# A change to a kernel

A Trainium2 kernel in Tile for eight cores. Each change is traced through the code before it is run; then its result is given, and at the end why.

## The inputs

From the reference program:

~~~python
D_MODEL = 1024
BATCH = 1
SEQ = 128
DEPTH = 1
DEC_BATCH = 1
DEC_SEQ = 512
PAST_LEN = 128
GRID_W = 64
H_A = 8
DK = 64
DV = 64
W_A = H_A * DV
W_B = 512
CONV_W = 3
CHUNK = 64
D_FF = ((8 * D_MODEL // 3 + 255) // 256) * 256
N_IN = 3 * H_A * DK + W_A + 2 * H_A + 2 * H_A + 3 * W_B + 2 * D_MODEL
SPLITS = tuple(np.cumsum([3 * H_A * DK, W_A, 2 * H_A, 2 * H_A, 3 * W_B]).tolist())
EPS = 1e-6
kernel_name = "hybrid_deltanet_shortconv_diffusion_step"
_drawn_inputs = setup_float32
def setup_float32(seed: int = 0) -> dict:
    key = jax.random.key(0)
    ks = jax.random.split(key, 20)
    nrm = lambda k, shape, s: jax.random.normal(k, shape, jnp.float32) * s
    dt = jnp.exp(jax.random.uniform(ks[10], (DEPTH, 2, H_A), jnp.float32,
                                    np.log(1e-3), np.log(1e-1)))
    return {
        "x_prompt": nrm(ks[0], (BATCH, SEQ, D_MODEL), 1.0),
        "x_sample": nrm(ks[1], (DEC_BATCH, DEC_SEQ, D_MODEL), 1.0),
        "state_delta": nrm(ks[2], (DEC_BATCH, DEPTH, 2, H_A, DK, DV), 0.05),
        "c": nrm(ks[3], (DEC_BATCH, D_MODEL), 1.0),
        "c_ctx": nrm(ks[4], (D_MODEL,), 1.0),
        "w_mod": nrm(ks[5], (DEPTH, D_MODEL, 6 * D_MODEL), 0.5 * D_MODEL ** -0.5),
        "b_mod": nrm(ks[6], (DEPTH, 6 * D_MODEL), 0.02),
        "norm_gains": 1.0 + nrm(ks[7], (DEPTH, 4, D_MODEL), 0.02),
        "w_in": nrm(ks[8], (DEPTH, D_MODEL, N_IN), D_MODEL ** -0.5),
        "conv_qkv": nrm(ks[9], (DEPTH, CONV_W, 3 * H_A * DK), CONV_W ** -0.5),
        "a_log": jnp.log(jax.random.uniform(ks[11], (DEPTH, 2, H_A), jnp.float32, 1.0, 16.0)),
        "dt_bias": dt + jnp.log(-jnp.expm1(-dt)),
        "onorm": 1.0 + nrm(ks[12], (DEPTH, DV), 0.02),
        "conv_sc": nrm(ks[13], (DEPTH, CONV_W, W_B), CONV_W ** -0.5),
        "w_branch_a": nrm(ks[14], (DEPTH, W_A, D_MODEL), W_A ** -0.5),
        "w_branch_b": nrm(ks[15], (DEPTH, W_B, D_MODEL), W_B ** -0.5),
        "w_out": nrm(ks[16], (DEPTH, D_MODEL, D_MODEL), D_MODEL ** -0.5),
        "w_ffn_in": nrm(ks[17], (DEPTH, D_MODEL, 2 * D_FF), D_MODEL ** -0.5),
        "w_ffn_out": nrm(ks[18], (DEPTH, D_FF, D_MODEL), D_FF ** -0.5),
    }
def setup_float32(seed=0):
    import zlib
    import numpy as np
    out = dict(_drawn_inputs(seed))
    spreads = {}
    factors = {'state_delta': 8.0, 'onorm': 8.0}
    for name, (base, spread) in spreads.items():
        noise = np.random.default_rng([zlib.crc32(name.encode()), seed]).standard_normal(out[name].shape)
        drawn = base * np.exp(spread * noise) if base else spread * noise
        out[name] = __import__('jax').numpy.asarray(drawn.astype(out[name].dtype))
    for name, factor in factors.items():
        out[name] = (out[name] * factor).astype(out[name].dtype)
    return out
def setup_inputs():
    return {k: jnp.asarray(v).astype(jnp.bfloat16) for k, v in setup_float32(0).items()}
~~~

## The kernel

This version passes the check below. Parts that the changes do not touch are left out, as marked.

~~~python
import numpy as np
import ml_dtypes
import concourse.bass as bass
from contextlib import ExitStack
from concourse import mybir
from concourse.libnrt import PhysicalAddress, get_dma_mask_from_physical, logical_to_physical_core_id
BF = mybir.dt.bfloat16
F32 = mybir.dt.float32
AF = mybir.ActivationFunctionType
OP = mybir.AluOpType
EPS = 1e-6
LEVELS = (1, 2, 4, 8, 16, 32)
SYNC = mybir.DependencyInfo(mybir.DependencyClass.Sync, mybir.DependencyReason.DATA)
def input_shard_spec():
    core = ("core_a", "core_b", "hbm")
    return {
        "a_log": (None, None, core),
        "dt_bias": (None, None, core),
        "conv_sc": (None, None, core),
        "state_delta": (None, None, None, core, None, None),
        "w_ffn_out": (None, "hbm", None),
    }
# ... lines 23 to 41 left out
def kernel(tc, ins, outs):
    nc = tc.nc
    V, A, G, T, SP = nc.vector, nc.scalar, nc.gpsimd, nc.tensor, nc.sync
# ... lines 45 to 47 left out
    NCONST = consts.shape[1]
    cdram = nc.inline_tensor(consts.astype(ml_dtypes.bfloat16))
    es = ExitStack()
    P = es.enter_context(tc.sbuf_pool(name="main", bufs=1))
    PS = es.enter_context(tc.psum_pool(name="ps", bufs=1))
    OV = es.enter_context(tc.sbuf_pool(name="ov", bufs=1))
    E0, W0, F0, C0 = 0, 24576, 24576 + 22528, 24576 + 22528 + 14080
    def ov(shape, dt, name, off):
        return OV.tile(shape, dt, name=name, offset=off)
    def e(i):
        return E0 + 1280 * i
    def f(i):
        return F0 + 1280 * i
    rot = [0]
    def slot(i):
        if i is None:
            i = rot[0] % 8
            rot[0] += 1
        return 2048 * i
    def bank(name, i=None):
        return PS.tile([128, 512], F32, name=name, offset=slot(i))
    def bankb(name, i=None):
        return PS.tile([128, 1024], BF, name=name, offset=slot(i))
    def sb(shape, dt, name, tag=None, bufs=None):
        kw = {"bufs": bufs} if bufs else {}
        if tag:
            kw["tag"] = tag
        return P.tile(shape, dt, name=name, **kw)
    es.enter_context(tc.manual_schedule(engines={mybir.EngineType.Activation, mybir.EngineType.PE}))
    def lnset():
        A.preload_act_table_set("natural_log_exp_and_others")
    def tanhset():
        A.preload_act_table_set("exp_and_others")
    def rsq(out, in_, eps, tmp):
        A.activation(tmp, in_, AF.Ln, bias=eps)
        A.activation(out, tmp, AF.Exp, scale=-0.5)
    hist = []
    def after(x, y):
        tc.add_manual_dep(x.ins, y.ins.name, SYNC, reason="order")
    def ld(out, in_, big=True):
        d = SP.dma_start(out=out, in_=in_)
        if big:
            if len(hist) >= 3:
                tc.add_manual_dep(d.ins, hist[-3].ins.name, SYNC, reason="paced loads")
            hist.append(d)
        return d
    X = [ov([128, 1024], BF, f"xin{i}", E0 + 2048 * i) for i in range(5)]
    CT = sb([128, 8, 2], BF, "ct")
    cin = sb([128, 2, 8], BF, "cin")
    IDN = sb([128, 128], BF, "idn")
    ROWS = sb([80, 128], BF, "rows")
# ... lines 99 to 105 left out
    A.dma_start(out=cin[:, 0, :], in_=ins["c"][0].rearrange("(p k) -> p k", p=128))
    A.dma_start(out=cin[:, 1, :], in_=ins["c_ctx"].rearrange("(p k) -> p k", p=128))
    A.dma_start(out=IDN[:], in_=cdram[:, 0:128])
    pidg = G.partition_id()
    ld(X[4][:], ins["x_prompt"][0], False)
    for i in range(4):
        ld(X[i][:], ins["x_sample"][0, i * 128:(i + 1) * 128, :], False)
    ld(WM1[:], wm[:, :, bass.ds(pid * 256, 256)], False)
    G.dma_start(out=ROWS2[0:3, :].rearrange("t (g p) -> t g p", g=2),
                in_=cq[:, 0:1024].rearrange("t (g n) -> t g n", g=2)[:, :, bass.ds(pidg * 64, 64)])
# ... lines 116 to 120 left out
    WIN = ov([128, 8, 704], BF, "win", W0)
    def ldwin(gs):
        for dst, srcc, n in gs:
            d = ld(WIN[:, :, dst:dst + n], wi[:, :, bass.ds(pid * n + srcc, n)])
            if dst in (128, 192):
                after(d, m1)
# ... lines 127 to 155 left out
    def p2p(arm, to_rank, out_ap, in_ap, s, inc):
        me = rank_of[arm.pa.phys]
        dst = phys[me - me % 8 + to_rank]
        pa = PhysicalAddress.from_phys(dst)
        m = get_dma_mask_from_physical(phys[me], dst)
        n = bin(m).count("1")
        while n > inc:
            m &= m - 1
            n -= 1
        cc.remote_dma(out_ap, in_ap, remote_sem=s, pid=pa.pnc, routing_id=pa.rid, dma_engine_mask=m)
    def to_pair(dst, srct, s):
        for arm in tc.SwitchCoreId([mybir.EngineType.Pool], n=128):
            p2p(arm, (rank_of[arm.pa.phys] % 8) ^ 1, dst, srct, s, 16)
        cc.wait_inc(s, 16, acquire=[dst])
    def to_zero(dst, srct, s):
        for arm in tc.SwitchCoreId([mybir.EngineType.Pool], n=128):
            me = rank_of[arm.pa.phys] % 8
            p2p(arm, 0, dst[:, me], srct, s, 8)
            if me == 0:
                cc.wait_inc(s, 64, acquire=[dst])
    def a2a(dst, srct, s):
        inc = cc.remote_dma_broadcast_einops(dst, srct, remote_sem=s, rearrange="R p S f -> S p R f")
        cc.wait_inc(s, inc, acquire=[dst])
    def gather(dst, srct, s):
        inc = cc.remote_dma_broadcast_einops(dst, srct, remote_sem=s, repeat="R p f -> S p R f")
        cc.wait_inc(s, inc, acquire=[dst])
# ... lines 182 to 191 left out
    def sqtile(i):
        return ov([128, 1024], BF, f"sqx{i}", E0 + 10240 + 2048 * (i % 2))
    def sq_act(i, t, c, j):
        A.activation(t[:, c], X[i][:, c], AF.Square, scale=1.0 / 32, accum_out=ssx[:, j:j + 1])
    def sq_dve(i, t, c, j):
        V.tensor_tensor_reduce(t[:, c], X[i][:, c], X[i][:, c], op0=OP.mult, op1=OP.add, scale=1.0 / 1024, scalar=0.0,
                               accum_out=ssx[:, j:j + 1])
    allc = slice(0, 1024)
    def stats(i):
        rsq(rsx[:, i:i + 1], ssx[:, i:i + 1], epsc[:, 0:1], rsx[:, i:i + 1])
    def xscale(i):
        xn = xns[i] = ov([128, 1024], BF, f"xn{i}", E0 + 14336 + 2048 * (i % 3))
        V.tensor_scalar(xn[:], X[i][:], rsx[:, i:i + 1], None, OP.mult)
    def xtr(i):
        for k in range(8):
            if i < 4:
                o = xtb[k // 2][:, (k % 2) * 512 + i * 128:(k % 2) * 512 + (i + 1) * 128]
            else:
                o = xtcs[k // 4][:, (k % 4) * 128:(k % 4) * 128 + 128]
            T.transpose(o, xns[i][:, k * 128:(k + 1) * 128], IDN[:])
    def keepwarm(rhs, n, w, lhs=IDN):
        warm = bank("warm", 7)
        for _ in range(n):
            T.matmul(warm[:, 0:w], lhs[:], rhs, start=True, stop=True)
    RT = sb([128, 80], F32, "rt")
    RT2 = sb([128, 10], F32, "rt2")
    def gain(i):
        return RT[:, 8 * i:8 * i + 8]
    def rows(src, dst, n):
        pr = bankb("pr", 5)
        T.transpose(pr[:, 0:n], src[0:n, :], IDN[0:n, 0:n])
        V.tensor_copy(dst[:], pr[:, 0:n])
    def modpart(W, nj, bk):
        pm = bank("pm", bk)
        for j in range(nj):
            for k in range(8):
                T.matmul(pm[:, 2 * j:2 * j + 2], W[:, k, j * 128:(j + 1) * 128], CT[:, k, :], start=(k == 0), stop=(k == 7))
        return pm
    def badd(dst, src, c0, n):
        V.tensor_tensor(dst[:], src[:].rearrange("p r (i g) -> p (r i) g", g=2),
                        RT[:, 32 + c0:32 + c0 + n].unsqueeze(2).broadcast_to([128, n, 2]), OP.add)
# ... lines 233 to 249 left out
    keepwarm(om1k[:].unsqueeze(1).broadcast_to([128, 4, 128]), 3, 512, om1k)
    xtr(0)
    keepwarm(om1k[:].unsqueeze(1).broadcast_to([128, 4, 128]), 2, 512, om1k)
    stats(2)
    stats(3)
    pm = modpart(WM1, 2, 7)
    xtr(1)
    m1 = V.tensor_copy(M1src[:], pm[:, 0:4])
    gather(MG1[:], M1src[:], sem[0])
    xscale(2)
    xscale(3)
    xtr(2)
    xtr(3)
    WBA = sb([128, 8, 32], BF, "wba")
    after(ld(WBA[:], wi[:, :, 2048:2080], False), m1)
    DTB = sb([128, 2], BF, "dtb")
    ALG = sb([128, 2], BF, "alg")
    d = SP.dma_start(out=DTB[:], in_=ins["dt_bias"][0].rearrange("d h -> h d").broadcast_to([128, 2]))
    after(d, m1)
    d = SP.dma_start(out=ALG[:], in_=ins["a_log"][0].rearrange("d h -> h d").broadcast_to([128, 2]))
    after(d, m1)
    CM = sb([128, NCONST - 128], BF, "cm")
    ldwin([(128, 1536, 64), (192, 1024, 64)])
    ld(CM[:, 0:1216], cdram[:, 128:1344])
    ldwin([(256, 2080 + 512, 64), (320, 2080 + 1024, 64), (384, 3616, 128), (512, 4640, 128), (640, 2080, 64)])
    ld(CM[:, 1216:], cdram[:, 1344:])
    SSm = [CM[:, 0:128], CM[:, 128:256]]
    TIB = [CM[:, 256:384], CM[:, 384:512]]
    ONB = CM[:, 512:640]
    OB = CM[:, 640:768]
    TIC = CM[:, 768:896].rearrange("p (d t) -> p d t", d=2)
    NEG = [CM[:, 896:960], CM[:, 960:1024]]
    IDC = CM[:, 1024:1088]
    def mask(b, d, transposed):
        i = 1088 + 192 * LEVELS.index(b) + 64 * (d + (1 if transposed else 0))
        return CM[:, i:i + 64].unsqueeze(1).broadcast_to([128, 5, 64])
    SBt = sb([128, 8, 64], BF, "sbt")
    ld(SBt[:, 0, :], ins["state_delta"][0, 0].rearrange("d h k v -> (d h k) v"), False)
    WM2 = ov([128, 8, 512], BF, "wm2", C0)
    for h in range(2):
        ld(WM2[:, 4 * h:4 * h + 4, :], wm[:, 4 * h:4 * h + 4, bass.ds(pid * 512 + 2048, 512)])
    XO = sb([80, 1024], BF, "xo")
    ld(XO[0:64, :], ins["x_sample"][0, bass.ds(pid * 64, 64), :])
    ld(XO[64:80, :], ins["x_prompt"][0, bass.ds(pid * 16, 16), :], False)
    WB = sb([128, 4, 1024], BF, "wb")
    WA = sb([128, 4, 1024], BF, "wa")
    for W, nm in ((WB, "w_branch_b"), (WA, "w_branch_a")):
        for h in range(2):
            ld(W[:, 2 * h:2 * h + 2, :], ins[nm][0].rearrange("(k p) n -> p k n", p=128)[:, 2 * h:2 * h + 2, :])
    WO = sb([128, 8, 1024], BF, "wo")
    for h in range(4):
        ld(WO[:, 2 * h:2 * h + 2, :], ins["w_out"][0].rearrange("(k p) n -> p k n", p=128)[:, 2 * h:2 * h + 2, :])
    WF = sb([128, 8, 2, 1408], BF, "wf")
    wfi = ins["w_ffn_in"][0].rearrange("(k p) (u n) -> p k u n", p=128, u=2)
    held = [(k, u) for k in range(8) for u in range(2)][10:]
    for k in range(8):
        for u in range(2):
            if (k, u) not in held:
                ld(WF[:, k, u], wfi[:, k, u, bass.ds(par * 1408, 1408)])
    mg1 = sb([128, 16, 2], F32, "mg1b")
    badd(mg1, MG1, 0, 16)
    A1 = sb([128, 8, 2], F32, "a1")
    V.scalar_tensor_tensor(A1[:], mg1[:, 8:16, :], 1.0, gain(0).unsqueeze(2).broadcast_to([128, 8, 2]), OP.add, OP.mult)
    rows(ROWS2, RT2, 10)
    HT = ov([128, 8, 640], BF, "ht", W0 + 11264)
    def cev(k, act):
        xc = xtcs[k // 4][:, (k % 4) * 128:(k % 4) * 128 + 128]
        if act:
            A.activation(HT[:, k, 512:640], xc, AF.Identity, scale=A1[:, k, 1:2], bias=mg1[:, k, 1:2])
        else:
            V.tensor_scalar(HT[:, k, 512:640], xc, A1[:, k, 1:2], mg1[:, k, 1:2], OP.mult, OP.add)
    cev(0, True)
    HORD = (4, 0, 6, 1, 7, 2, 5, 3)
    ALAT = (6, 7, 5)
    for k in (4, 0, 1, 2, 3) + ALAT:
        xl = xtb[k // 2][:, (k % 2) * 512:(k % 2) * 512 + 512]
        if k in ALAT:
            A.activation(HT[:, k, 0:512], xl, AF.Identity, scale=A1[:, k, 0:1], bias=mg1[:, k, 0:1])
        else:
            V.tensor_scalar(HT[:, k, 0:512], xl, A1[:, k, 0:1], mg1[:, k, 0:1], OP.mult, OP.add)
    def latmm(o, c0, n, k):
        T.matmul(o[0:n, :], WIN[:, k, c0:c0 + n], HT[:, k, 0:512], start=(k == 0), stop=(k == 7))
    def ctxmm(o, c0, n):
        for k in range(8):
            T.matmul(o[0:n, 0:128], WIN[:, k, c0:c0 + n], HT[:, k, 512:640], start=(k == 0), stop=(k == 7))
    def diag(col, lo, hi, name):
        d = sb([128, 3, hi - lo], BF, name)
        for t in range(3):
            G.tensor_scalar(d[lo:hi, t, :], IDN[lo:hi, lo:hi], RT2[lo:hi, col + t:col + t + 1], None, OP.mult)
        return d
    DQK = diag(0, 0, 128, "dqk")
    DVd = diag(3, 64, 128, "dv")
    def pads(name):
        pl = sb([128, 8, 66], BF, name + "l")
        pc = sb([128, 130], BF, name + "c")
        G.memset(pl[:, :, 0:1], 0.0)
        G.memset(pl[:, :, 65:66], 0.0)
        G.memset(pc[:, 0:1], 0.0)
        G.memset(pc[:, 129:130], 0.0)
        return pl, pc
    def r8(t):
        return t.rearrange("p (r t) -> p r t", r=8)
    def s8(t, a, b):
        return t[:, a:b].rearrange("p (s t) -> p s t", s=8)
    def dc(t, n=5):
        return t.rearrange("p (d c) -> p d c", d=2)
    def bc(t):
        return t.unsqueeze(2).broadcast_to([128, 2, 5])
    def c5(t, d):
        return t[:, 5 * d:5 * d + 5, :]
    def p5(b):
        return b[:, 0:320].rearrange("p (c t) -> p c t", t=64)
    def cht(t):
        return t.rearrange("p (c h t) -> p c h t", h=2, t=64)
    def hs(h):
        return slice(64 * h, 64 * h + 64)
    units = []
    def pfill(n):
        for _ in range(n):
            if units:
                units.pop(0)()
    av = []
    def afill(n):
        for _ in range(n):
            if av:
                av.pop(0)()
    dv = []
    def dfill(n):
        for _ in range(n):
            if dv:
                dv.pop(0)()
    def lat_units(o, c0, n, then=None, drain=True):
        for k in range(8):
            def u(k=k):
                if k == 0 and drain:
                    if drain == True:
                        dfill(len(dv))
                    afill(len(av))
                latmm(o(), c0, n, k)
                if k == 7 and then:
                    then()
            units.append(u)
    def ctx_units(o, c0, n, then=None):
        for q in range(2):
            def u(q=q):
                for k in range(4 * q, 4 * q + 4):
                    T.matmul(o()[0:n, :], WIN[:, k, c0:c0 + n], HT[:, k, 512:640], start=(k == 0), stop=(k == 7))
                if q == 1 and then:
                    then()
            units.append(u)
    def conv_units(D, lo, hi, pl, pc, ol, oc, then=None, drain=True):
        for t in range(3):
            def m(t=t):
                if t == 0 and drain:
                    dfill(len(dv))
                T.matmul(ol()[lo:hi, :], D[lo:hi, t, :], pl[lo:hi, :, t:t + 64], start=(t == 0), stop=(t == 2))
            units.append(m)
        def u():
            for t in range(3):
                T.matmul(oc()[lo:hi, :], D[lo:hi, t, :], pc[lo:hi, t:t + 128], start=(t == 0), stop=(t == 2))
            if then:
                then()
        units.append(u)
    QKl, QKc = pads("qkp")
    VVl, VVc = pads("vvp")
    CXl, CXc = pads("cx")
    WB4 = sb([128, 8, 4], BF, "wb4")
    pv = V.partition_id()
    V.tensor_copy(WB4[:], WBA[:].rearrange("p k (j h) -> p k h j", h=8)[:, :, bass.ds(pv, 1), :].squeeze(2))
    XS = ov([64, 640], BF, "xs", f(9))
    Ev = ov([128, 640], BF, "ev", f(6))
    Sv = ov([128, 640], BF, "sv", f(7))
    VV2 = ov([128, 640], BF, "vv2", f(5))
    EGt = sb([128, 2, 8, 80], BF, "egt")
    bk = {}
    def B(name, i):
        def get():
            if name not in bk:
                bk[name] = bank(name, i)
            return bk[name]
        return get
    pctx = bank("pctx", 5)
    pqA, pqB = bank("pqA", 0), bank("pqB", 1)
    pba = bank("pba", 6)
    def t1_lat():
        dv.append(lambda: V.tensor_copy(VVl[:, :, 1:65], r8(bk["p1"][:])))
    def t1_ctx():
        bk["t1c"] = True
        dv.append(lambda: V.tensor_copy(VVc[:, 1:129], pctx[:, 128:256]))
    def t2_lat():
        dv.append(lambda: V.tensor_copy(XS[:, 0:512], bk["p2"][64:128, :]))
        dv.append(lambda: V.tensor_tensor(CXl[0:64, :, 1:65], r8(bk["p2"][0:64, :]), r8(XS[:, 0:512]), OP.mult))
    def t2_ctx():
        dv.append(lambda: V.tensor_copy(XS[:, 512:640], pctx[64:128, 256:384]))
        dv.append(lambda: V.tensor_tensor(CXc[0:64, 1:129], pctx[0:64, 256:384], XS[:, 512:640], OP.mult))
    def gc_done(j):
        return lambda: av.append(lambda: A.activation(EGt[:, j, :, 64:80], r8(bk["fc"][:, 128 + 128 * j:256 + 128 * j]), AF.Exp, scale=-1.0))
    def ctxs_done():
        gc_done(0)()
        gc_done(1)()
    def gate_done(j, r0, r1):
        L = []
        fl = lambda t: t.rearrange("p r t -> p (r t)")
        def ln():
            L.append(sb([128, 640], F32, "lng", tag="lnt", bufs=2))
            A.activation(L[0][:, 0:80 * (r1 - r0)], fl(EGt[:, j, r0:r1, :]), AF.Ln, bias=1.0)
        def last():
            bk["last"] = A.activation(fl(GTs[j][:, r0:r1, :]), L[0][:, 0:80 * (r1 - r0)], AF.Exp, scale=-1.0)
            if r1 == 8:
                a2a(GTr[j][:], GTs[j][:], sem[(2, 5)[j]])
        def run():
            av.append(lambda: A.activation(EGt[:, j, r0:r1, 0:64], bk[f"g{j}" if r0 == 0 else "g1b"][:, 64 * r0:64 * r1].rearrange("p (r t) -> p r t", t=64),
                                           AF.Exp, scale=-1.0))
            av.append(ln)
            av.append(last)
        return run
    def half_units(o, c0, n, h, then):
        for k in range(8):
            def u(k=k):
                T.matmul(o()[0:n, 256 * h:256 * h + 256], WIN[:, k, c0:c0 + n], HT[:, k, 256 * h:256 * h + 256],
                         start=(k == 0), stop=(k == 7))
                if k == 7:
                    then()
            units.append(u)
    def mod2_units():
        def u(j):
            def run():
                pm = B("pm2", 6)()
                for k in range(8):
                    T.matmul(pm[:, 2 * j:2 * j + 2], WM2[:, k, j * 128:(j + 1) * 128], CT[:, k, :], start=(k == 0), stop=(k == 7))
                if j == 3:
                    V.tensor_copy(M2src[:], pm[:, 0:8])
                    gather(MG2[:], M2src[:], sem[3])
            return run
        units.extend(u(j) for j in range(4))
    def lc(name, lo):
        return lambda: B("fc", 0)()[:, lo:lo + 128]
    lat_units(B("p1", 2), 128, 128, t1_lat)
    ctx_units(lambda: pctx[:, 128:256], 128, 128, t1_ctx)
    ctx_units(lambda: pctx[:, 256:384], 256, 128, t2_ctx)
    conv_units(DVd, 64, 128, VVl, VVc, B("pvl", 3), lambda: pqB[:, 384:512],
               lambda: bk.setdefault("vdone", True), False)
    lat_units(B("p2", 2), 256, 128, t2_lat, False)
    ctx_units(lambda: B("fc", 0)()[:, 0:128], 640, 64)
    ctx_units(lambda: B("fc", 0)()[:, 128:256], 384, 128)
    ctx_units(lambda: B("fc", 0)()[:, 256:384], 512, 128, ctxs_done)
    lat_units(B("g0", 3), 384, 128, gate_done(0, 0, 8), False)
    lat_units(B("bgl", 2), 640, 64)
    for h in range(2):
        half_units(B(("g1", "g1b")[h], (1, 3)[h]), 512, 128, h, gate_done(1, 4 * h, 4 * h + 4))
    mod2_units()
    pds = [bank("pd", 4 - d) for d in range(2)]
    p0 = bank("p0", 7)
    for k in HORD:
        T.matmul(p0[:], WIN[:, k, 0:128], HT[:, k, 0:512], start=(k == HORD[0]), stop=(k == HORD[-1]))
    def bamm(*cs):
        for c in cs:
            for k in range(8):
                T.matmul(pba[:, 4 * c:4 * c + 4], HT[:, k, c * 128:(c + 1) * 128], WB4[:, k, :], start=(k == 0), stop=(k == 7))
    def qkconv(r, o):
        for t in range(3):
            T.matmul(o[:, 0:256], DQK[:, t, :], QKl[:, r:r + 4, t:t + 64], start=(t == 0), stop=(t == 2))
    cev(1, True)
    cev(2, True)
    for k in (4, 5, 6, 7):
        cev(k, False)
    A.copy(QKl[:, 0:4, 1:65], p0[:, 0:256].rearrange("p (r t) -> p r t", t=64))
    V.tensor_copy(QKl[:, 4:8, 1:65], p0[:, 256:512].rearrange("p (r t) -> p r t", t=64))
    cev(3, True)
    bamm(0)
    qkconv(0, pqA)
    for k in (0, 1, 2, 4, 5, 6, 7, 3):
        T.matmul(pctx[:, 0:128], WIN[:, k, 0:128], HT[:, k, 512:640], start=(k == 0), stop=(k == 3))
    V.tensor_copy(QKc[:, 1:129], pctx[:, 0:128])
    qkconv(4, pqB)
    bamm(1)
    for t in range(3):
        T.matmul(pqB[:, 256:384], DQK[:, t, :], QKc[:, t:t + 128], start=(t == 0), stop=(t == 2))
    bamm(2, 3, 4)
    pfill(3)
    for d in range(2):
        T.matmul(pds[d][:, 0:320], IDN[:], NEG[d].unsqueeze(1).broadcast_to([128, 5, 64]), start=True, stop=False)
    HA, HB = slice(0, 256), slice(256, 640)
    XB = sb([128, 2, 10], F32, "xb")
    AX = sb([128, 2, 10], F32, "ax")
    GL = sb([128, 2, 10], F32, "gl")
    NEA = sb([128, 2], F32, "nea")
    Eq = ov([128, 640], BF, "eq", f(1))
    Sq = ov([128, 640], BF, "sq", f(2))
    Lq = sb([128, 640], F32, "lnt", tag="lnt", bufs=2)
    QK2 = ov([128, 640], BF, "qk2", f(0))
    SQ = ov([128, 640], BF, "sqk", f(3))
    RN = ov([128, 640], BF, "rn", f(4))
    KT = sb([128, 5, 64], BF, "kt")
    QT = sb([128, 5, 64], BF, "qt")
    pnA, pgs, pnB = bank("pnA", 7)[:, 0:256], pba[:, 32:64], bank("pnB", 0)[:, 0:384]
    A.activation(NEA[:], ALG[:], AF.Exp)
    A.activation(Eq[:, HA], pqA[:, 0:256], AF.Exp, scale=-1.0)
    A.activation(Lq[:, HA], Eq[:, HA], AF.Ln, bias=1.0)
    A.activation(Sq[:, HA], Lq[:, HA], AF.Exp, scale=-1.0)
    A.activation(Eq[:, HB], pqB[:, 0:384], AF.Exp, scale=-1.0)
    A.activation(Lq[:, HB], Eq[:, HB], AF.Ln, bias=1.0)
    V.tensor_tensor(QK2[:, HA], Sq[:, HA], pqA[:, 0:256], OP.mult)
    V.tensor_tensor(SQ[:, HA], QK2[:, HA], QK2[:, HA], OP.mult)
    abv = pba[:, 0:20].rearrange("p (c t d) -> p t d c", c=5, t=2)
    V.tensor_tensor(dc(XB[:, 0, :]), abv[:, 1], bc(DTB[:]), OP.add)
    V.tensor_copy(dc(AX[:, 1, :]), abv[:, 0])
    V.scalar_tensor_tensor(AX[:, 0, :], XB[:, 0, :], -1.0, XB[:, 0, :], OP.mult, OP.max)
    A.activation(AX[:], AX[:], AF.Exp, scale=-1.0)
    A.activation(AX[:], AX[:], AF.Ln, bias=1.0)
    A.activation(Sq[:, HB], Lq[:, HB], AF.Exp, scale=-1.0)
    V.scalar_tensor_tensor(XB[:, 0, :], XB[:, 0, :], 0.0, AX[:, 0, :], OP.max, OP.add)
    V.tensor_scalar(GL[:, 1, :], AX[:, 1, :], -1.0, None, OP.mult)
    V.scalar_tensor_tensor(dc(GL[:, 0, :]), dc(XB[:, 0, :]), -1.0, bc(NEA[:]), OP.mult, OP.mult)
    GHL = sb([128, 2, 2, 10], BF, "ghl")
    V.tensor_copy(GHL[:, 0], GL[:])
    V.tensor_tensor(GHL[:, 1], GL[:], GHL[:, 0], OP.subtract)
    V.tensor_tensor(QK2[:, HB], Sq[:, HB], pqB[:, 0:384], OP.mult)
    V.tensor_tensor(SQ[:, HB], QK2[:, HB], QK2[:, HB], OP.mult)
    GT = sb([128, 2, 10, 64], BF, "gt")
    for x in range(2):
        (V, G)[x].tensor_tensor(GT[:, x].rearrange("p (d c) t -> p d c t", d=2), TIC.unsqueeze(2).broadcast_to([128, 2, 5, 64]),
                                dc(GHL[:, x, 0, :]).unsqueeze(3).broadcast_to([128, 2, 5, 64]), OP.mult)
    T.matmul(pnA, OB, SQ[:, HA], start=True, stop=True)
    pfill(4)
    for d in range(2):
        for ty, lt in ((0, TIB[d]), (1, SSm[d]), (2, ONB)):
            o = pgs[:, 10 * ty + 5 * d:10 * ty + 5 * d + 5]
            for x in range(2):
                T.matmul(o, lt, GHL[:, x, 0, 5 * d:5 * d + 5], start=(x == 0), stop=(x == 1 and ty != 1))
            if ty == 1:
                for x in range(2):
                    T.matmul(o, IDN[:], GHL[:, x, 1, 5 * d:5 * d + 5], start=False, stop=(x == 1))
    EGS = sb([128, 3, 10], F32, "egs")
    EI = sb([128, 10, 64], F32, "ei")
    BD = ov([128, 10, 64], BF, "bdec", e(18))
    EG = ov([128, 10, 64], BF, "eg", e(0))
    pfill(2)
    T.matmul(pnB, OB, SQ[:, HB], start=True, stop=True)
    for d in range(2):
        for x in range(2):
            T.matmul(pds[d][:, 0:320], IDN[:], GHL[:, x, 1, 5 * d:5 * d + 5].unsqueeze(2).broadcast_to([128, 5, 64]),
                     start=False, stop=False)
    for x in range(2):
        for d in range(2):
            T.matmul(pds[d][:, 0:320], SSm[d], GT[:, x, 5 * d:5 * d + 5, :], start=False, stop=(x == 1))
    LN2 = sb([128, 640], F32, "lnt2", tag="lnt", bufs=2)
    A.activation(LN2[:, HA], pnA, AF.Ln, bias=epsc[:, 2:3])
    A.activation(RN[:, HA], LN2[:, HA], AF.Exp, scale=-0.5)
    A.activation(EGS[:], pgs[:, 0:30].rearrange("p (t g) -> p t g", t=3), AF.Exp)
    A.activation(LN2[:, HB], pnB, AF.Ln, bias=epsc[:, 2:3])
    A.activation(RN[:, HB], LN2[:, HB], AF.Exp, scale=-0.5)
    for d in range(2):
        A.activation(c5(BD, d), p5(pds[d]), AF.Exp)
    for a, b in ((0, 2), (2, 5)):
        if a:
            pfill(1)
            dfill(1)
        for h in range(2):
            V.tensor_tensor(KT[hs(h), a:b], cht(QK2[64:128, :])[:, a:b, h, :], cht(RN[64:128, :])[:, a:b, h, :], OP.mult)
    for h in range(2):
        G.tensor_tensor(QT[hs(h)], cht(QK2[0:64, :])[:, :, h, :], cht(RN[0:64, :])[:, :, h, :], OP.mult)
    pkk = bank("pkk", 6)
    for c in range(5):
        for h in range(2):
            T.matmul(pkk[hs(h), c * 64:c * 64 + 64], KT[hs(h), c, :], KT[hs(h), c, :], start=True, stop=True)
    pkq = bank("pkq", 0)
    U = ov([128, 10, 64], BF, "u", e(14))
    UT = ov([128, 10, 64], BF, "ut", e(15))
    ATK = sb([128, 10, 128], BF, "atk")
    M = ov([128, 10, 64], BF, "m0", e(1))
    N = ov([128, 10, 64], BF, "n0", e(3))
    idb = IDC.unsqueeze(1).broadcast_to([128, 5, 64])
    OF = {b: ov([128, 10, 64], BF, f"of{b}", e({2: 16, 4: 17, 8: 7, 16: 8, 32: 9}[b])) for b in LEVELS[1:]}
    ptk2 = bankb("ptk2", 0)[:, 0:320].rearrange("p (c t) -> p c t", t=64)
    KTOK = sb([128, 5, 64], BF, "ktok")
    for c in range(5):
        for h in range(2):
            T.transpose(ptk2[hs(h), c, :], KT[hs(h), c, :], IDN[hs(h), hs(h)])
    def egm(d):
        pe = bank("pe", 4 - d)
        for x in range(2):
            T.matmul(pe[:, 0:320], ONB, GT[:, x, 5 * d:5 * d + 5, :], start=(x == 0), stop=(x == 1))
        A.activation(c5(EG, d), p5(pe), AF.Exp)
    dfill(1)
    egm(0)
    egm(1)
    pfill(1)
    for d in range(2):
        V.tensor_tensor(c5(U, d), p5(pkk), c5(BD, d), OP.mult)
    for d in range(2):
        V.tensor_tensor(c5(M, d), c5(U, d), mask(1, d, False), OP.mult)
    for d in range(2):
        V.tensor_tensor(c5(M, d), c5(M, d), idb, OP.add)
    for d in range(2):
        pu = bankb("pu", (4, 7)[d])
        for c in range(5):
            for h in range(2):
                T.transpose(pu[hs(h), c * 64:c * 64 + 64], U[hs(h), 5 * d + c, :], IDN[hs(h), hs(h)])
        A.copy(c5(UT, d), p5(pu))
    A.copy(KTOK[:], ptk2)
    pfill(5)
    for d in range(2):
        V.tensor_tensor(c5(OF[2], d), c5(UT, d), mask(2, d, True), OP.mult)
    for d in range(2):
        V.tensor_tensor(c5(N, d), c5(UT, d), mask(1, d, True), OP.mult)
    for d in range(2):
        V.tensor_tensor(c5(N, d), c5(N, d), idb, OP.add)
    dfill(2)
    for b in LEVELS[2:]:
        for d in range(2):
            G.tensor_tensor(c5(OF[b], d), c5(UT, d), mask(b, d, True), OP.mult)
    def mm20(out, lhs, rhs, last=True):
        for c in range(5):
            for h in range(2):
                T.matmul(out[hs(h), c * 64:c * 64 + 64], lhs(h, c), rhs(h, c), start=last, stop=last or c == 4)
    VT = sb([128, 5, 64], BF, "vt")
    KE = ov([128, 10, 64], BF, "ke", e(10))
    ZS = sb([128, 5, 64], BF, "zs")
    ZT = ov([64, 640], BF, "zt", f(1))
    EQ = ov([128, 10, 128], BF, "eq2", e(11))
    Lv = sb([128, 640], F32, "lnt", tag="lnt", bufs=2)
    A.activation(Ev[0:64, 0:512].rearrange("p (r t) -> p r t", t=64), VVl[0:64, :, 1:65], AF.Exp, scale=-1.0)
    A.activation(Ev[0:64, 512:640], VVc[0:64, 1:129], AF.Exp, scale=-1.0)
    for d in range(2):
        e5 = lambda t: t[:, 5 * d:5 * d + 5].unsqueeze(2).broadcast_to([128, 5, 64])
        G.tensor_tensor(c5(KE, d), KTOK[:], e5(EGS[:, 0, :]), OP.mult)
        G.tensor_tensor(ATK[:, 5 * d:5 * d + 5, 64:128], KTOK[:], e5(EGS[:, 1, :]), OP.mult)
    def act2():
        while "vdone" not in bk:
            pfill(1)
        A.activation(Ev[64:128, 0:512], bk["pvl"][64:128, :], AF.Exp, scale=-1.0)
        A.activation(Ev[64:128, 512:640], pqB[64:128, 384:512], AF.Exp, scale=-1.0)
    def act4():
        A.activation(Lv[:], Ev[:], AF.Ln, bias=1.0)
    def act8():
        A.activation(Sv[:], Lv[:], AF.Exp, scale=-1.0)
    def side2():
        for d in range(2):
            V.tensor_tensor(ATK[:, 5 * d:5 * d + 5, 0:64], p5(pkq), c5(BD, d), OP.mult)
    def side4():
        pass
    def side8():
        V.tensor_tensor(VV2[64:128, 0:512], Sv[64:128, 0:512], bk["pvl"][64:128, :], OP.mult)
        V.tensor_tensor(VV2[64:128, 512:640], Sv[64:128, 512:640], pqB[64:128, 384:512], OP.mult)
    def side16():
        ptk = bankb("ptk", 1)
        for c in range(5):
            T.transpose(ptk[:, c * 64:c * 64 + 64], VV2[64:128, c * 128:(c + 1) * 128], IDN[64:128, 64:128])
        V.tensor_copy(VT[:], p5(ptk))
        dfill(len(dv))
        scv(0, True)
        G.tensor_tensor(ZT[:, 0:512].rearrange("p (r t) -> p r t", t=64), Sv[0:64, 0:512].rearrange("p (r t) -> p r t", t=64),
                        VVl[0:64, :, 1:65], OP.mult)
        G.tensor_tensor(ZT[:, 512:640], Sv[0:64, 512:640], VVc[0:64, 1:129], OP.mult)
    def side32():
        for h in range(2):
            G.tensor_scalar(ZS[hs(h)], cht(ZT[:])[:, :, h, :], RT2[0:64, 9:10], None, OP.mult)
    SCV = {}
    def scv(t, lat):
        if not SCV:
            SCV[0] = ov([64, 640], F32, "scv", e(7))
        w = RT2[0:64, 6 + t:7 + t]
        o, i = (r8(SCV[0][:, 0:512]), CXl[0:64, :, t:t + 64]) if lat else (SCV[0][:, 512:640], CXc[0:64, t:t + 128])
        if t:
            V.scalar_tensor_tensor(o, i, w, o, OP.mult, OP.add)
        else:
            V.tensor_scalar(o, i, w, None, OP.mult)
    sides = {2: side2, 4: side4, 8: side8, 16: side16, 32: side32}
    acts = {2: act2, 4: act4, 8: act8, 16: lambda: None, 32: lambda: None}
    for d in range(2):
        G.tensor_tensor(EQ[:, 5 * d:5 * d + 5, 0:64], QT[:], c5(EG, d), OP.mult)
        G.tensor_tensor(EQ[:, 5 * d:5 * d + 5, 64:128], idb, EGS[:, 2, 5 * d:5 * d + 5].unsqueeze(2).broadcast_to([128, 5, 64]), OP.mult)
    for b in LEVELS[1:]:
        x = LEVELS.index(b)
        PP = ov([128, 10, 64], BF, f"pp{b}", e(5 + x % 2))
        M2 = ov([128, 10, 64], BF, f"m{b}", e(1 + x % 2))
        N2 = ov([128, 10, 64], BF, f"n{b}", e(3 + x % 2))
        for d in range(2):
            pp = bank("pp_", (5, 4, 6, 7)[d + 2 * (x % 2)])
            mm20(pp, lambda h, c: OF[b][hs(h), 5 * d + c, :], lambda h, c: M[hs(h), 5 * d + c, :])
            A.copy(c5(PP, d), p5(pp))
        acts[b]()
        afill(2 if b > 8 else 0)
        pfill(2)
        afill(1 if b > 8 else 0)
        for d in range(2):
            pm_ = bank("pm_", (5, 4, 6, 7)[d + 2 * (1 - x % 2)])
            mm20(pm_, lambda h, c: N[hs(h), 5 * d + c, :], lambda h, c: PP[hs(h), 5 * d + c, :])
            V.tensor_tensor(c5(M2, d), p5(pm_), c5(M, d), OP.add)
        if b < 32:
            for d in range(2):
                pn = bank("pn_", (5, 4, 6, 7)[d + 2 * (x % 2)])
                mm20(pn, lambda h, c: PP[hs(h), 5 * d + c, :], lambda h, c: N[hs(h), 5 * d + c, :])
                V.tensor_tensor(c5(N2, d), p5(pn), c5(N, d), OP.add)
        if b == 2:
            for c in range(5):
                for h in range(2):
                    T.matmul(pkq[hs(h), c * 64:c * 64 + 64], KT[hs(h), c, :], QT[hs(h), c, :], start=True, stop=True)
        pfill(2)
        sides[b]()
        dfill(2)
        M, N = M2, N2
    scv(1, True)
    Wt = ov([128, 10, 64], BF, "wt", e(17))
    Ut = sb([128, 10, 64], BF, "utok")
    QA = sb([128, 10, 128], BF, "qa")
    def bterm(o, d, i):
        c, h = i // 2, i % 2
        T.matmul(o[hs(1 - h), :], ATK[hs(h), 5 * d + c, 64:128], Ut[hs(h), 5 * d + c, :], start=True, stop=True)
    def aterm(o, d, i, st):
        c, h = i // 2, i % 2
        T.matmul(o[hs(1 - h), :], QA[hs(h), 5 * d + c, 64:128], st[hs(h), :], start=True, stop=True)
    GS = ((0, 1, 2, 3), (5, 6, 7, 8), (4, 9))
    gsl = [slice(gs[0], gs[-1] + 1, 1 if len(gs) == 4 else 5) for gs in GS]
    def pqm(y):
        pq = bank("pq", (6, 7, 4)[y])
        for x, g in enumerate(GS[y]):
            for h in range(2):
                T.matmul(pq[hs(h), x * 128:x * 128 + 128], Wt[hs(h), g, :], ATK[hs(h), g, :], start=True, stop=True)
        V.tensor_tensor(QA[:, gsl[y], :], EQ[:, gsl[y], :], pq[:, 0:len(GS[y]) * 128].rearrange("p (x f) -> p x f", f=128), OP.subtract)
    def pu2(d):
        o = bank("pu2", (1, 5)[d])
        mm20(o, lambda h, c: M[hs(h), 5 * d + c, :], lambda h, c: VT[hs(h), c, :])
        A.copy(c5(Ut, d), p5(o))
    for d in range(2):
        pw = bank("pw", (5, 4)[d])
        mm20(pw, lambda h, c: M[hs(h), 5 * d + c, :], lambda h, c: KE[hs(h), 5 * d + c, :])
        if d:
            V.tensor_copy(c5(Wt, d), p5(pw))
        else:
            A.copy(c5(Wt, d), p5(pw))
    pu2(0)
    pqm(0)
    pu2(1)
    pqm(1)
    pB = bank("pB", 1)
    BtS = sb([128, 8, 64], F32, "bts")
    for s in range(7):
        bterm(pB[:, s * 64:s * 64 + 64], 0, s)
        bterm(pB[:, s * 64:s * 64 + 64], 1, 7 - s)
    A.copy(BtS[:, 0:7, :], pB[:, 0:448].rearrange("p (s v) -> p s v", v=64))
    pqm(2)
    scv(2, True)
    POS = {1: 0, 2: 1, 4: 2, 0: 3, 3: 4}
    poe = bank("poe", 4)
    def oterm(i, c, h, terms):
        k = POS[c]
        o = poe[hs(h), k * 64:k * 64 + 64] if k < 3 else pol[hs(h), (k - 3) * 64:(k - 3) * 64 + 64]
        for x in range(2):
            T.matmul(o, Ut[hs(h), 5 * x + c, :], ATK[hs(h), 5 * x + c, 0:64], start=(x == 0), stop=False)
        for x, (st, g) in enumerate(terms):
            T.matmul(o, st[hs(h), :], QA[hs(h), g, 0:64], start=False, stop=(x == len(terms) - 1))
    pfill(2)
    todo = {}
    pBc = bank("pBc", 5)
    SC = sb([128, 64], BF, "sc")
    OSQ = sb([128, 320], BF, "osq")
    OZ = sb([128, 5, 64], BF, "oz")
    RO = sb([128, 5, 64], BF, "ro")
    LNO = sb([128, 320], F32, "lno", tag="lnt", bufs=2)
    osv = Os[:].rearrange("p (c h) t -> p c h t", h=2)
    v64 = lambda t: t.rearrange("p (c t) -> p c t", t=64)
    def onorm_in(p, k0, k1):
        n = 64 * (k1 - k0)
        A.activation(OSQ[:, 64 * k0:64 * k1], p[:, 0:n], AF.Square)
        if k0:
            V.tensor_tensor(OZ[:, 0:4:3, :], v64(p[:, 0:128]), ZS[:, 0:4:3, :], OP.mult)
        else:
            V.tensor_tensor(OZ[:, 1:3, :], v64(p[:, 0:128]), ZS[:, 1:3, :], OP.mult)
            V.tensor_tensor(OZ[:, 4, :], p[:, 128:192], ZS[:, 4, :], OP.mult)
    def onorm_mm(pm, k0, k1):
        c = slice(64 * k0, 64 * k1)
        T.matmul(pm[:, c], om64[:], OSQ[:, c], start=True, stop=True)
        rsq(RO[:].rearrange("p c t -> p (c t)")[:, c], pm[:, c], epsc[:, 0:1], LNO[:, c])
    def onorm_out(k0, k1):
        for h in range(2):
            cs, ks = (slice(0, 4, 3), slice(3, 5)) if k0 else (slice(1, 3), slice(0, 2))
            V.tensor_tensor(osv[:, cs, h, 0:64], OZ[hs(h), cs, :], RO[hs(h), ks, :], OP.mult)
            if not k0:
                V.tensor_tensor(Os[:, 4 * h:4 * h + 4, 64:80], OZ[hs(h), 4, :].rearrange("p (s t) -> p s t", t=16),
                                RO[hs(h), 2, :].rearrange("p (s t) -> p s t", t=16), OP.mult)
    for s in range(7):
        pS = bank("pS", (6, 7)[s % 2])
        aterm(pS[:, 0:64], 0, s, SBt[:, s, :])
        aterm(pS[:, 0:64], 1, 7 - s, SBt[:, s, :])
        V.tensor_tensor(SBt[:, s + 1, :], pS[:, 0:64], BtS[:, s, :], OP.add)
        if s > 0:
            afill(1)
        if 1 <= s <= 3:
            scv(s - 1, False)
        if s >= 4:
            if s == 6:
# ... lines 843 to 850 left out
        elif s == 0:
            for r in range(2):
                bterm(pBc[:, r * 64:r * 64 + 64], 0, 8 + r)
                bterm(pBc[:, r * 64:r * 64 + 64], 1, 9 - r)
            A.copy(SC[:], pBc[:, 0:64])
            A.copy(BtS[:, 7, :], pBc[:, 64:128])
        elif s == 2:
            oterm(8, 4, 0, ((SC[:], 9),))
            oterm(9, 4, 1, ((SC[:], 4),))
        pfill(1)
    for i in (7, 0):
        oterm(i, i // 2, i % 2, ((SBt[:, i, :], i // 2), (SBt[:, 7 - i, :], 5 + i // 2)))
    while "bgl" not in bk or len(units) > 20:
        pfill(1)
    V.tensor_tensor(Us[:, :, 64:80], s8(bk["fc"][0:64], 0, 128), s8(SCV[0], 512, 640), OP.mult)
    V.tensor_tensor(Us[:, :, 0:64], s8(bk["bgl"][0:64], 0, 512), s8(SCV[0], 0, 512), OP.mult)
    a2a(Ur[:], Us[:], sem[1])
    onorm_in(pol, 3, 5)
    pfill(2)
    onorm_mm(pmle, 3, 5)
    onorm_out(0, 3)
    onorm_out(3, 5)
    a2a(Or[:], Os[:], sem[4])
    def idle(n):
        warm = bank("warm")
        for _ in range(n):
            T.matmul(warm[:], IDN[:], WO[:, 0, 0:512], start=True, stop=True)
    dfill(len(dv))
    pfill(len(units) - 4)
    def pairup(r, name):
        t = sb([128, 4, 80], BF, name)
        rv = r[:].rearrange("p (k h) t -> p k h t", h=2)
        for h in range(2):
            p = V.tensor_copy(t[hs(h)], rv[:, :, h, :])
        return t, p
    UP, _ = pairup(Ur, "up")
    afill(len(av))
    rot[0] = 6
    def mtile(lhs, rhs, nk, name, jr=((0, 6), (6, 8)), at=(None, None, None)):
        bs = []
        for (a, b), i in zip(jr, at):
            bs.append(bank(name + str(a), i))
            for j in range(a, b):
                for k in range(nk):
                    T.matmul(bs[-1][:, (j - a) * 80:(j - a) * 80 + 80], lhs(k, j), rhs(k), start=(k == 0), stop=(k == nk - 1))
        return bs
    def h4(t, i):
        return t[:, 4 * i:4 * i + 4, :]
    JR = ((0, 6), (6, 8))
    def h6(t, i):
        return t[:, JR[i][0]:JR[i][1], :]
    def b6(bk, i):
        n = JR[i][1] - JR[i][0]
        return bk[:, 0:80 * n].rearrange("p (j t) -> p j t", j=n)
    pfill(2)
    yb = mtile(lambda k, j: WB[:, k, j * 128:(j + 1) * 128], lambda k: UP[:, k, :], 4, "yb", at=(2, 4))
    YB = ov([128, 8, 80], BF, "ybs", f(9))
    for i in range(2):
        A.copy(h6(YB, i), b6(yb[i], i))
    TB = ov([128, 8, 80], BF, "tb", f(0))
    OPr, _ = pairup(Or, "opr")
    pfill(len(units))
    ya = mtile(lambda k, j: WA[:, k, j * 128:(j + 1) * 128], lambda k: OPr[:, k, :], 4, "ya", at=(5, 7))
    MT = ov([128, 8, 80], BF, "mt", f(1))
    TA = ov([128, 8, 80], BF, "ta", f(2))
# ... lines 916 to 927 left out
    XOT = sb([128, 8, 80], BF, "xot")
    A.copy(XOT[:], pxo[:, 0:640].rearrange("p (k t) -> p k t", k=8))
    XSQ = ov([128, 8, 80], BF, "xsq", f(6))
    A.activation(XSQ[:], XOT[:], AF.Square)
# ... lines 932 to 935 left out
    FC = [slice(i, i + 256) for i in range(0, 1024, 256)]
# ... lines 937 to 942 left out
    def wgt(k, j):
        return WG[k][:, 0, j * 128:(j + 1) * 128]
# ... lines 945 to 949 left out
    AG = ov([128, 8, 80], BF, "ag", e(14))
# ... lines 951 to 963 left out
    GRP = ((0, 64), (64, 80))
    A2X = ov([128, 8, 80], BF, "a2x", f(7))
    def expand(dst, srct):
        for g, (a, b) in enumerate(GRP):
            G.tensor_copy(dst[:, :, a:b], srct[:, :, g:g + 1].broadcast_to([128, 8, b - a]))
# ... lines 969 to 974 left out
    XG = ov([128, 8, 80], BF, "xg", f(5))
# ... lines 976 to 979 left out
    WG = [ov([128, 1, 1024], BF, f"wg{k}", W0 + 2048 * k) for k in range(11)]
    wgo = ins["w_ffn_out"][0].rearrange("(k p) n -> p k n", p=128)
    for k, u in held:
        after(ld(WF[:, k, u], wfi[:, k, u, bass.ds(par * 1408, 1408)]), bk["last"])
    for k in range(11):
        ld(WG[k][:], wgo[:, k:k + 1, :])
    JY = ((0, 4), (4, 6), (6, 8))
    yy = mtile(lambda k, j: WO[:, k, j * 128:(j + 1) * 128], lambda k: MT[:, k, :], 8, "yy", JY)
    YS = ov([128, 8, 80], BF, "ys_", f(8))
    YSQ = ov([128, 8, 80], BF, "ysq", f(3))
    Z = ov([128, 8, 80], BF, "z", f(4))
    XY = ov([128, 8, 80], BF, "xy", f(0))
    def y3(t, i):
        return t[:, JY[i][0]:JY[i][1], :]
    def yb3(i):
        return yy[i][:, 0:80 * (JY[i][1] - JY[i][0])].rearrange("p (j t) -> p j t", t=80)
    for i in range(3):
        if i == 2:
            A.activation(y3(YSQ, i), yb3(i), AF.Square)
        A.copy(y3(YS, i), yb3(i))
        if i < 2:
            V.tensor_tensor(y3(YSQ, i), y3(YS, i), y3(YS, i), OP.mult)
# ... lines 1002 to 1005 left out
    def rb4(r):
        return r[:].unsqueeze(1).broadcast_to([128, 4, 80])
# ... lines 1008 to 1044 left out
    YG = ov([128, 8, 80], BF, "yg", f(2))
# ... lines 1046 to 1049 left out
    ACT = [ov([128, 11, 80], BF, "acto", C0), ov([128, 11, 80], BF, "actp", C0 + 1792)]
# ... lines 1051 to 1066 left out
    for k in range(8):
        T.transpose(pxt[0:80, k * 128:(k + 1) * 128], X1[:, k, :], IDN[:])
    A.copy(X1T[:], pxt[0:80, :])
    lnset()
    yp = mtile(wgt, lambda k: ACT[1][:, k, :], 11, "yp")
    for i in range(2):
        A.copy(h6(Ys, i), b6(yp[i], i))
    to_pair(Yr[:], Ys[:], sem2[2])
    JO = ((0, 4), (4, 7), (7, 8))
    yo = mtile(wgt, lambda k: ACT[0][:, k, :], 11, "yo", JO)
    YF = ov([128, 8, 80], BF, "yf", f(8))
    YF2 = ov([128, 8, 80], BF, "yf2", f(9))
    pofs = [bankb("pof0"), bankb("pof1")]
    def yg(i):
        V.tensor_tensor(h4(YG, i), h4(YF, i), h4(GT2, i), OP.mult)
    def ytr(i):
        for k in range(4):
            T.transpose(pofs[i][0:80, k * 128:(k + 1) * 128], YG[:, 4 * i + k, :], IDN[:])
    def jo(t, i):
        return t[:, JO[i][0]:JO[i][1], :]
# ... lines 1087 to 1103 left out
    FT = ov([80, 512], BF, "ft", f(10))
# ... lines 1105 to 1127 left out
~~~

## The check

Each version is built for the chip and then run in the instruction-level simulator with its race detector on. The run must end, and the outputs must be finite and agree with the reference within bounds. A version can fail by a data race, a semaphore race, a deadlock, NaN or inf, wrong values, a read of memory that it has not written, or a refusal by the build. The simulator fills memory that was never written with NaN and refuses most reads of bytes that still belong to an earlier tile. Tile gives a tile its slot at its first write; tiles of one tag take their slots in the order in which the code first writes them, while other ready work may be reordered; a deadlock over slots is found when the kernel is built. The race detector takes semaphore waits and drains, with what follows from them, as order. Queue order serves between TensorE's matmuls and transposes, except in the row-tile case below; on another engine it does not order a compute instruction's write after an earlier compute instruction's read, whatever the distance. It also counts as data races, when nothing orders them, two engines on one PSUM bank and 32-partition quadrant, reads included; two matmuls from different row tiles of one tiling mode into one bank and quadrant; and two Pool instructions in which different Q7 cores both read or both write the same 16 partitions, the cores being counted from each operand's start partition. A wait on an engine's compute instruction covers its earlier compute instructions. Most reads of SBUF or PSUM bytes last written under another tensor's name are refused, padding included.

## Change 1, to the kernel above

~~~diff
--- before.py
+++ after.py
@@ -432,7 +432,7 @@
     pqA, pqB = bank("pqA", 0), bank("pqB", 1)
     pba = bank("pba", 6)
     def t1_lat():
-        dv.append(lambda: V.tensor_copy(VVl[:, :, 1:65], r8(bk["p1"][:])))
+        av.append(lambda: A.copy(VVl[:, :, 1:65], r8(bk["p1"][:])))
     def t1_ctx():
         bk["t1c"] = True
         dv.append(lambda: V.tensor_copy(VVc[:, 1:129], pctx[:, 128:256]))
@@ -584,15 +584,15 @@
     EI = sb([128, 10, 64], F32, "ei")
     BD = ov([128, 10, 64], BF, "bdec", e(18))
     EG = ov([128, 10, 64], BF, "eg", e(0))
-    pfill(2)
     T.matmul(pnB, OB, SQ[:, HB], start=True, stop=True)
     for d in range(2):
         for x in range(2):
             T.matmul(pds[d][:, 0:320], IDN[:], GHL[:, x, 1, 5 * d:5 * d + 5].unsqueeze(2).broadcast_to([128, 5, 64]),
                      start=False, stop=False)
-    for x in range(2):
-        for d in range(2):
-            T.matmul(pds[d][:, 0:320], SSm[d], GT[:, x, 5 * d:5 * d + 5, :], start=False, stop=(x == 1))
+    for d in range(2):
+        for x in (1, 0):
+            T.matmul(pds[d][:, 0:320], SSm[d], GT[:, x, 5 * d:5 * d + 5, :], start=False, stop=(x == 0))
+    pfill(2)
     LN2 = sb([128, 640], F32, "lnt2", tag="lnt", bufs=2)
     A.activation(LN2[:, HA], pnA, AF.Ln, bias=epsc[:, 2:3])
     A.activation(RN[:, HA], LN2[:, HA], AF.Exp, scale=-0.5)
@@ -601,10 +601,8 @@
     A.activation(RN[:, HB], LN2[:, HB], AF.Exp, scale=-0.5)
     for d in range(2):
         A.activation(c5(BD, d), p5(pds[d]), AF.Exp)
+    afill(1)
     for a, b in ((0, 2), (2, 5)):
-        if a:
-            pfill(1)
-            dfill(1)
         for h in range(2):
             V.tensor_tensor(KT[hs(h), a:b], cht(QK2[64:128, :])[:, a:b, h, :], cht(RN[64:128, :])[:, a:b, h, :], OP.mult)
     for h in range(2):
@@ -631,12 +629,12 @@
         for x in range(2):
             T.matmul(pe[:, 0:320], ONB, GT[:, x, 5 * d:5 * d + 5, :], start=(x == 0), stop=(x == 1))
         A.activation(c5(EG, d), p5(pe), AF.Exp)
-    dfill(1)
     egm(0)
     egm(1)
     pfill(1)
     for d in range(2):
         V.tensor_tensor(c5(U, d), p5(pkk), c5(BD, d), OP.mult)
+    dfill(1)
     for d in range(2):
         V.tensor_tensor(c5(M, d), c5(U, d), mask(1, d, False), OP.mult)
     for d in range(2):
@@ -648,7 +646,7 @@
                 T.transpose(pu[hs(h), c * 64:c * 64 + 64], U[hs(h), 5 * d + c, :], IDN[hs(h), hs(h)])
         A.copy(c5(UT, d), p5(pu))
     A.copy(KTOK[:], ptk2)
-    pfill(5)
+    pfill(6)
     for d in range(2):
         V.tensor_tensor(c5(OF[2], d), c5(UT, d), mask(2, d, True), OP.mult)
     for d in range(2):
~~~

### Trace

1. The hunks in diff order.
 - Hunk 1: `t1_lat` queues an `A.copy` on `av` instead of a `V.tensor_copy` on `dv`. It touches VVl, and `p1` in PSUM bank 2.
 - Hunk 2: `pfill(2)` moves from before `pnB` to after the `pds` sums. Those sums now run d outer with x in (1, 0), and `stop=(x == 0)`. It touches banks 0, 4, 3, GT and SSm.
 - Hunk 3: `afill(1)` is added after the BD activations, and the `pfill(1)` and `dfill(1)` inside the KT loop go.
 - Hunk 4: `dfill(1)` before `egm(0)` moves to after the U products.
 - Hunk 5: `pfill(5)` becomes `pfill(6)`.

2. Unit numbering, needed for every count. The list is built as follows:
 - 0–7: p1 (`t1_lat` at 7).
 - 8–9: pctx 128:256 (`t1_ctx` at 9).
 - 10–11: pctx 256:384 (`t2_ctx` at 11).
 - 12–14: the latent conv.
 - 15: the context conv, which sets `vdone`.
 - 16–23: p2.
 - 24–29: fc.
 - 30–37: g0.
 - 38–45: bgl.
 - 46–61: the two g1 halves.
 - 62–65: mod2.

 Old fills up to the point after UT are 3, 4, 2, 1, 1, 5, which is 16. New fills are 3, 4, 2, 1, 6, also 16. From there on every later fill pops the same unit as before.

3. Who writes VVl before unit 12 reads it? Unit 12 runs `T.matmul(ol()[lo:hi, :], D[lo:hi, t, :], pl[lo:hi, :, t:t + 64], ...)`. New sequence: `pfill(3)` runs 0–2, `pfill(4)` runs 3–6, and the moved `pfill(2)` runs 7 and 8. Unit 7 ends with `then()`, so `av` holds one entry. `afill(1)` pops it, and the copy is traced before unit 12, which comes only in `pfill(6)`. Could `av` hold something older, so that `afill(1)` pops another entry? The other appenders are `gc_done` (unit 29) and `gate_done` (37 and later), and the drain in unit 0 found an empty list. The popped entry is the VVl copy. Tile sees the write before the read and makes the wait.

4. Who writes VVc before unit 15 reads it? `pfill(1)` after `egm(1)` runs unit 9, which appends the VVc copy to `dv`. VVl no longer sits in front of it, so `dv` has length 1. The moved `dfill(1)` after U pops exactly that. `pfill(6)` then runs 10–15; unit 11 appends two entries, and unit 15 reads VVc already written. The `dfill(2)` after N pops the two `t2_ctx` entries, as before. The order inside that pair holds: XS is written, then read by the product. Later `dfill` calls meet the same list as in the passing code.

5. Is the ACT copy legal? The source `r8(bk["p1"][:])` is fp32 PSUM [128, 8, 64]. The destination is bf16 SBUF `VVl[:, :, 1:65]`, also [128, 8, 64]. ScalarE reads PSUM and writes SBUF. Copy is a cheap function that the Trainium skill says stands in every activation table set, so the set made active by `lnset` or `tanhset` does not matter. The pad columns 0 and 65 come from `G.memset` on other elements, and their order to the conv is tracked on VVl whichever engine fills the middle.

6. Bank 2: who follows `p1`? `p2` is first written at unit 16, and `p1` is released after its only reader, now the ACT copy. PE unit 16 waits on an ACT instruction traced much earlier. The p1 sum closed at unit 7 with `stop=(k == 7)`, so the read meets a finished group, and the dependency from unit 7 to the copy keeps ACT and PE apart on that bank.

7. The `pds` sums. Per d the bank order is: NEG with `start=True`, two GHL low parts with `stop=False`, then GT x=1 with stop False and GT x=0 with stop True. Each group has one start and one end. Bank 4 (d=0) and bank 3 (d=1) are different banks, so no start clears the other's bits. The same five terms are summed; only fp32 rounding order differs. GT[:, 1] comes from the Pool product and GT[:, 0] from the Vector one; both are traced above the matmuls, so reading x=1 first only alters which wait comes first. SSm[d] pairs with slices `5 * d:5 * d + 5`, unchanged.

8. Does any other matmul start a group in those banks meanwhile? Units 7 and 8 formerly ran before the sums, in banks 2 and 5; they now run after. Unit 9 used to come before pkk and now follows `egm(1)`; it is in bank 5, region 128:256. `pvl` takes bank 3 at unit 12, after `pd` and `pe` there were read by BD and EG activations traced earlier. That closes the bank 3 reuse.

9. Can a cycle arise, since PE and ACT keep written order? ACT: LN2, RN, EGS, LN2, RN, BD 0, BD 1, VVl copy, then EG 0, EG 1, UT 0, UT 1, KTOK. PE: pnB, the pds sums, units 7 and 8, pkk, ptk2, pe 0, pe 1, unit 9, pu, units 10–15.
 - The copy waits for unit 7. Unit 7 needs only WIN and HT. PE entries before it need SQ, GHL, GT and the freeing of bank 0, where pnB follows pqA; those come from Vector, Pool and ACT work traced before LN2.
 - EG 0 waits for pe 0. That waits for BD 0 to leave bank 4, and BD 0 precedes it on ACT.
 - pkk needs KT from RN and bank 6 from pba, freed by EGS: also earlier on ACT.
 - Unit 12 waits for the copy, which already precedes EG 0.

 All edges point backward in written order, so no loop forms.

10. The Vector side: the VVc copy waits for unit 9, and unit 9 waits only for earlier pctx accesses, the last being the QKc copy. Unit 10 writes another column range of bank 5 after the VVc read; both are one tile, `pctx`, so Tile serializes that same-bank pair of engines. Bank 5 is next taken by `pm_` at level 2, after the two `t2_ctx` readers traced by `dfill(2)`.

11. Waits going with the removed lines: the loop's `pfill(1)` and `dfill(1)` carried unit 9 and the VVl copy, both replaced above. KT never read either. Later readers of VVl are `Ev` on ACT, the same engine as the new writer. Does queue order suffice there? The Trainium skill says a same-engine read soon after a write is not safe without a semaphore; Tile tracks this read-after-write by tile history and emits the wait. Pool's ZT product and conv units get cross-engine waits from the same history.

12. Rotating tags: `lnt` is written by Lq, LN2, Lv, lng and LNO in the same relative order, because no `ln` entry moved. No new tile, no growth and no semaphore change appears.

13. Weighing: counts, group flags, lists and queue orders all close. The riskiest new access is the VVl copy on ACT ahead of unit 12, closed by `afill(1)` following the moved `pfill(2)`, with `pfill(6)` restoring 16 units before `act2`. The forecast is that the version should pass. The left-out lines are not known to touch these buffers, which leaves a small remainder.

Verdict before the run: it passes the check (chance of passing: 92 in 100).

### Result

The version passed the check.

## Why change 1 passed

A near version deadlocked:

~~~text
concourse.bass_interp.DeadlockException: Deadlock detected!
Tile pm__730 (needed by I-731, InstMatmult from kernel.py::662) is waiting for a slot of tag 'offset=10240 bytes=2048 bufs=1 align_bytes=32' of pool 'ps' (bufs=1); all of that tag's slots are held by pctx_393.
If the tiles on a line above must be live at the same time, raise bufs= for their tag or give some of them another tag.
If tiles on the same bytes must be live at the same time, give one of them other bytes, for example with offset= or a larger ring window.
Core 0, ins I-732, InstMatmult from kernel.py::662 deadlocked waiting for instruction I-731, InstMatmult from kernel.py::662 to start in instruction I-732
[cut]
~~~

From that version to this one:

~~~diff
--- before.py
+++ after.py
@@ -632,7 +632,8 @@
     egm(0)
     egm(1)
-    pfill(2)
+    pfill(1)
     for d in range(2):
         V.tensor_tensor(c5(U, d), p5(pkk), c5(BD, d), OP.mult)
+    dfill(1)
     for d in range(2):
         V.tensor_tensor(c5(M, d), c5(U, d), mask(1, d, False), OP.mult)
@@ -646,5 +647,5 @@
         A.copy(c5(UT, d), p5(pu))
     A.copy(KTOK[:], ptk2)
-    pfill(5)
+    pfill(6)
     for d in range(2):
         V.tensor_tensor(c5(OF[2], d), c5(UT, d), mask(2, d, True), OP.mult)
~~~

The easiest place to break was bank 5. `pctx` sits there, and `pm_` for d=0 at level 2 is the next tile on those bytes, so every reader of `pctx` has to finish before `pm_` can take its slot. Its last readers are the VVc copy queued by `t1_ctx` and the two entries queued by `t2_ctx`.

In the passing version `pfill(1)` runs unit 9, which queues the VVc copy, and `dfill(1)` after the U products takes it off at once. `pfill(6)` then runs 10–15, and `dfill(2)` after the N additions takes exactly the two `t2_ctx` entries. `pctx` then has no reader left.

The near version runs the same 16 units but lacks that `dfill(1)`. Its `dfill(2)` takes the VVc copy and the XS copy and leaves the product reading `pctx[0:64, 256:384]` for the `dfill(2)` at the end of level 2, behind `pm_`. The message fits: `pm__730` wants `offset=10240` (5 × 2048), held by `pctx_393`.

The rule, from the message and the code: a one-slot tile stays held until its last access, and `manual_schedule` lists PE. The printed lines of the message do not show what kept the late product from being scheduled ahead; likely its traced position. The near version also traces unit 15's read of VVc before the VVc copy; the effect of that was not run.

On a chip. No chip run of this version is shown, and a pass in the simulator leaves that open.

The trace in hindsight. The forecast was right. Step 4 decided it, with step 10: `dfill(1)` takes the VVc copy, so `dfill(2)` empties the two `t2_ctx` entries before `pm_` takes bank 5.

Step 10 is false in "waits only for earlier pctx accesses, the last being the QKc copy": unit 8 writes `pctx[:, 128:256]` after that copy, and unit 9 also reads WIN and HT. The conclusion stands, since all of these are traced earlier. Step 7 misnames its "two GHL low parts": `GHL[:, x, 1, ...]` with x = 0 is the rounded value and only x = 1 is the remainder; the count of five terms is right.

The unit numbers and both sums of 16 recount correctly. The pass settles the doubt about the left-out lines for the simulator only.

To carry over. When deferred instructions are popped by count from a list, recount the list after every moved pop, and check that the last reader of a one-slot PSUM tile is popped before the next tile on that bank is first written.
